# A change to a kernel

A Trainium2 kernel in raw Bass. Each change is traced through the code before it is run; then its result is given, and at the end why.

## The inputs

From the reference program:

~~~python
D_MODEL = 1024
BATCH = 1
SEQ = 512
DEPTH = 1
CHUNK = 128
RET_HEADS = 4
RET_DK = 128
RET_DV = 256
RET_QK_W = RET_HEADS * RET_DK
RET_V_W = RET_HEADS * RET_DV
SGU_GROUPS = 4
SGU_W = 1024
SGU_GW = SGU_W // SGU_GROUPS
D_FF = 2816
CONV_W = 3
ROPE_BASE = 10000.0
EPS = 1e-6
IN_SPLITS = (RET_QK_W, RET_QK_W, RET_V_W, RET_V_W, SGU_W, SGU_W, D_MODEL, D_MODEL)
IN_W = sum(IN_SPLITS)
HEAD_DIM = 64
A_HEADS = 8
A_KV_HEADS = 2
IDX_HEADS = 8
IDX_DIM = 64
TOPK_MAX = 256
B_HEADS = 8
B_KV_HEADS = 2
WINDOW = 128
Q_BLOCK = 128
D_FF_2 = 4 * D_MODEL
ROPE_THETA = 10000.0
RMS_EPS = 1e-6
LN_EPS = 1e-6
A_Q = A_HEADS * HEAD_DIM
A_KV = A_KV_HEADS * HEAD_DIM
IDX_Q = IDX_HEADS * IDX_DIM
B_Q = B_HEADS * HEAD_DIM
B_KV = B_KV_HEADS * HEAD_DIM
SPLIT_SIZES = (A_Q, A_KV, A_KV, IDX_Q, IDX_DIM, IDX_HEADS, B_Q, B_KV, B_KV, D_MODEL, D_MODEL)
D_IN = sum(SPLIT_SIZES)
_drawn_inputs = setup_inputs
def setup_inputs(seed=0):
    out = dict(first_inputs(seed))
    for name, value in second_inputs(seed + 1).items():
        if name != "x":
            out[name + "_2"] = value
    return out
def setup_inputs(seed=0):
    import zlib
    import numpy as np
    out = dict(_drawn_inputs(seed))
    spreads = {}
    factors = {'sgu_ln_b': 3.733,
     'b_spatial': 4.121,
     'conv_b': 3.042,
     'attn_norm_w_2': 8.0,
     'idx_k_norm_w_2': 8.0,
     'idx_k_norm_b_2': 8.0,
     'sinks_2': 41.012,
     'mlp_norm_w_2': 4.093,
     'final_norm_w_2': 8.05}
    for name, (base, spread) in spreads.items():
        noise = np.random.default_rng([zlib.crc32(name.encode()), seed]).standard_normal(out[name].shape)
        drawn = base * np.exp(spread * noise) if base else spread * noise
        out[name] = __import__('jax').numpy.asarray(drawn.astype(out[name].dtype))
    for name, factor in factors.items():
        out[name] = (out[name] * factor).astype(out[name].dtype)
    return out
~~~

## The kernel

This version passes the check below. Parts that the changes do not touch are left out, as marked.

~~~python
import concourse.bass as bass
from concourse import mybir
from contextlib import ExitStack
P = 128
D = 1024
S = 512
NT = S // P
KT = D // P
RET_H, RET_DK, RET_DV = 4, 128, 256
SGU_G = 4
FF = 2816
FB = FF // P
FF2 = 4096
HD = 64
HEADS, KV_HEADS = 8, 2
TOPK = min(256, S // 4)
EPS = 1e-6
NEG = -1.0e30
LOWEST = -3.0e38
STRIP = (2 * NT - 1) * P
IN1_G = 2 * RET_H * RET_DK + RET_H * RET_DV
IN1_U = IN1_G + RET_H * RET_DV
# ... lines 23 to 31 left out
IB_W = IN2_BQ - IN2_IQ2
PAIRS = 2 * NT * HEADS
TILE = [0, 1, 2, 3, 3, 2, 1, 0]
HEAD = [0, 4, 1, 5, 2, 6, 3, 7]
GA_IN = 7
GA_PARTS = 4 * (KT - GA_IN)
PARTS = [2 + 4 * n for n in range(GA_PARTS)] + [23 + n * 11 // 13 for n in range(13)] + [34, 34, 35]
A_T_AT = [2, 3, 4, 5, 6]
def part_of(n):
    if n < GA_PARTS:
        return 0, GA_IN + n // 4, n % 4, 4
    n -= GA_PARTS
    return 1, n // 2, n % 2, 2
def pair(kind, p):
    return [(kind, 2 * p), (kind, 2 * p + 1)] if 0 <= p < PAIRS // 2 else []
# ... lines 47 to 63 left out
def in_order(rank):
    return [e for step in ATTENTION for e in sorted(step, key=rank)]
def later(kind, ranks):
    steps = [[] for _ in range(len(ATTENTION) + 1)]
    for p, step in enumerate(ATTENTION):
        for e in sorted(step, key=lambda e: ranks[p % 2].get(e[0], 4)):
            steps[p + (e[0] == kind)].append(e)
    return [e for p, step in enumerate(steps)
            for e in sorted(step, key=lambda e: 3 if e[0] == kind else ranks[p % 2].get(e[0], 4))]
def has_ticket(kind, n):
    if kind == "part":
        return part_of(n)[2] == part_of(n)[3] - 1
    return kind not in ("values", "sums", "o_split")
ATTENTION = attention_steps()
EVENTS = [e for step in ATTENTION for e in step]
ACT_EVENTS = in_order(lambda e: {"logits": 0, "probs_T": 1, "out_T": 2, "o_split": 4}.get(e[0], 3))
DVE_EVENTS = later("out_T", {0: {"logits": 0, "probs_T": 1, "sums": 2}, 1: {"probs_T": 0, "sums": 1, "logits": 2}})
TICKETED = [e for e in EVENTS if has_ticket(*e)]
RETENTION = [("scores", 0), ("scores", 1), ("values", 0), ("scores", 2), ("values", 1),
             ("scores", 3), ("values", 2), ("values", 3)]
TICKETS = [("h1", 8), ("qkvg", 8), ("conv_cols", 1), ("spatial_T", 1), ("vg", 12), ("qk_T", 8), ("g_end", 4), ("ret", 24), ("sv", 8),
# ... lines 85 to 90 left out
UNITS = [("qkvg", 12), ("sv", 4), ("u", 4), ("a_ret", 4), ("y_ret", 4), ("a_sgu", 4), ("y_sgu", 4),
# ... lines 92 to 94 left out
def starts(parts):
    at, out = 0, {}
    for name, n in parts:
        out[name] = at
        at += n
    return out, at
T0, N_TICKETS = starts(TICKETS)
ROTATING, COLUMN_BANK, VALUES_BANK = 5, 5, 6
PROBS_B, PROBS_A = 8, 8
LATE_COLUMNS = ((1, KT - 2), (1, KT - 1))
def banks():
    out, rotating = [], 0
    for t in range(N_TICKETS):
        n = t - T0["attention"]
        if not 0 <= n < len(TICKETED):
            out.append(t % 8)
        elif TICKETED[n][0] == "part" and part_of(TICKETED[n][1])[:2] not in LATE_COLUMNS:
            out.append(COLUMN_BANK)
        else:
            out.append(rotating % ROTATING)
            rotating += 1
    return out
BANK = banks()
TURN = [BANK[:t].count(BANK[t]) for t in range(N_TICKETS)]
U0, N_UNITS = starts(UNITS)
UNIT = 2048
GIVEN = [0, *range(U0["out1"], N_UNITS)]
JOINT = {phase: U0[phase] + n - 2 for phase, n in (("out1", 4), ("down1", FB // 2), ("out2", 4))}
NEXT = {"out1": "up1", "down1": "kv_iq", "out2": "up2"}
def slot_tables():
    slot, free = {u: u % 2 for u in range(N_UNITS)}, {u: u for u in range(N_UNITS)}
    for phase, u in JOINT.items():
        slot[u], slot[u + 1] = (phase, 0), u % 2
        free[u], free[u + 1] = u - 1, u
        if phase in NEXT:
            slot[u + 2], slot[u + 3] = (u + 1) % 2, (phase, 1)
            free[u + 2], free[u + 3], free[u + 4] = u + 1, u + 1, u + 3
    return slot, free
SLOT, FREE = slot_tables()
def raw_count(u):
    return 32 * (u // 2 + u % 2)
def hi_count(u):
    return sum((v in GIVEN) == (u in GIVEN) for v in range(u + 1))
def event(kind, n):
    return T0["attention"] + TICKETED.index((kind, n))
def column_ticket(which, c):
    return event("part", next(n for n in range(len(PARTS)) if part_of(n)[:2] == (which, c) and has_ticket("part", n)))
B_KV = [T0["b_kv_0"], T0["b_kv_0"] + 1, T0["b_kv_1"], T0["b_kv_1"] + 1]
G_B = [T0["g_b_0"], T0["g_b_1"], T0["g_b_2"]] + [T0["g_b_3"] + n for n in range(5)]
G_A = [T0["g_a"] + c for c in range(GA_IN)] + [column_ticket(0, c) for c in range(GA_IN, KT)]
Y_B = [column_ticket(1, c) for c in range(KT)]
OTB_AT = 40
HI_AT = {1: U0["y_b"], GA_PARTS + 1: U0["y_b"] + 1, GA_PARTS + 9: U0["y_a"]}
def completion_order():
    order = list(range(N_TICKETS))
    for phase, h in (("out1", "h2"), ("down1", "h3"), ("out2", "h4")):
        o, h, k = T0[phase], T0[h], T0["kv_iq"]
        after = [o, o + 1, o + 2, o + 3, o + 4, h, h + 1, o + 5, o + 6, h + 2, h + 3, o + 7]
        if phase == "down1":
            after += [k, h + 4, h + 5, k + 1, h + 6, h + 7, k + 2, k + 3]
        for n, t in enumerate(after):
            order[t] = o + n
    return order
ORDER = completion_order()
FF2_Q = FF2 // 1024
PRODUCTS = ("A11 B11", "A12 B21", "S1 T1", "S2 T2", "S4 B22", "S3 T3", "A22 T4")
LOADS = ("B11", "B21", "B12", "B22")
CHAIN = {0: "a", 1: "b", 2: "c", 3: "a", 4: "c", 5: "a", 6: "a"}
OPENS = (0, 1, 2)
TO_X = ((0, 0), (0, 0), (2, 1), (0, 1), (0, 1), (2, 1), (2, 0))
VECTOR_LOW = (2, 3, 5, 6)
BETWEEN = (("up", 0), ("down", 0), ("down", 1), ("up", 1), ("down", 2), ("down", 3), ("up", 2), ("down", 4), ("down", 5),
           ("up", 3), ("down", 6))
def second_mlp():
    up = [[("up", q, j) for j in range(4)] for q in range(FF2_Q)]
    down = [[("down", q, n) for n in range(7)] for q in range(FF2_Q)]
    out = up[0][2:]
    for q in range(FF2_Q - 1):
        out += [up[q + 1][n] if kind == "up" else down[q][n] for kind, n in BETWEEN]
    return out + down[FF2_Q - 1]
STREAM = second_mlp()
AT = {step: v for v, step in enumerate(STREAM)}
RAW_SLOTS, W_SLOTS, A_SLOTS = 5, 3, 3
def low_count(v):
    by_vector = [kind == "down" and n in VECTOR_LOW for kind, _, n in STREAM]
    return by_vector[v], by_vector[:v + 1].count(by_vector[v])
def raw_places():
    free = [(None, s) for s in range(RAW_SLOTS)]
    place, turn, after, used = {}, {}, {}, [0] * RAW_SLOTS
    for v, (kind, q, j) in enumerate(STREAM):
        names = [j] if kind == "up" else LOADS if j == 0 else ()
        for name in names:
            freed, s = free.pop(0)
            used[s] += 1
            place[kind, q, name], turn[kind, q, name], after[kind, q, name] = s, used[s], freed
        if kind == "up":
            free.append((v, place[kind, q, j]))
        elif j >= 3:
            free.append((v, place[kind, q, {3: "B11", 4: "B22", 5: "B12", 6: "B21"}[j]]))
    return place, turn, after
PLACE, RAW_TURN, RAW_AFTER = raw_places()
HELD = {"B11": "B11", "B21": "B21", "B12": "B12", "B22": "B22", "T1": "B11", "T2": "B11", "T3": "B12", "T4": "B21"}
ADDS = ("T1", "T2", "T3", "T4")
TOKEN_SUMS = ("S3", "S1", "S2", "S4")
def tail_banks():
    out = []
    for kind, q, j in STREAM:
        for k in range(2):
            if kind == "up":
                out.append((2 + 2 * (j % 2) if q == 0 else 2 if j == 0 else 6 * (q % 2)) + k)
            else:
                out.append({"a": 6 * (q % 2), "b": 2, "c": 4}[CHAIN[j]] + k)
    return out
TAIL_BANK = tail_banks()
class Count:
    def __init__(self, engine, sem):
        self.engine, self.sem, self.n = engine, sem, 0
    def up(self, instruction):
        instruction.then_inc(self.sem, 1)
        self.n += 1
    def wait(self):
        if self.n:
            self.engine.wait_ge(self.sem, self.n)
    def take(self, n=1):
        self.n += n
        self.engine.wait_ge(self.sem, self.n)
def two_blocks(nc: bass.Bass, a, out: bass.AP):
    f32 = mybir.dt.float32
    f32r = mybir.dt.float32r
    ALU = mybir.AluOpType
    ACT = mybir.ActivationFunctionType
    ctx = ExitStack()
    with ctx:
        BASE = (nc.sbuf_base + 31) // 32 * 32
        KB = 1024
        def at(name, shape, offset, dt=f32):
            return nc.alloc_sbuf_tensor_at(name, shape, dt, offset=int(BASE + offset))
# ... lines 232 to 247 left out
        A = small0 + 3776 + 832
# ... lines 249 to 343 left out
        spare = {(phase, n): [at(f"{part}_{phase}_{n}", [P, UNIT], A + k * KB, f32r)
                              for part, k in zip(("spare_hi", "spare_lo"), pair)]
                 for phase, pairs in spare_at.items() for n, pair in enumerate(pairs)}
        def tail_raw_of(v):
            kind, q, j = STREAM[v]
            name = j if kind == "up" else HELD[PRODUCTS[j].split()[1]]
            return tail_raw[PLACE[kind, q, name]]
        def tail_slot(v):
            s = U0["up2"] % 2
            return [(w_hi[:, s, :], w_lo[:, s, :]), (tail_hi3[:, :], tail_lo3[:, :]),
                    (w_hi[:, 1 - s, :], w_lo[:, 1 - s, :])][v % W_SLOTS]
        def tokens_of(q, name):
            if name == "S3":
                return s3[:, :, :]
            k, t = {"A11": (0, 0), "S2": (0, 0), "A12": (1, 0), "S4": (1, 0), "A21": (0, 1), "S1": (0, 1),
                    "A22": (1, 1)}[name]
            return f2[q % 2][:, 4 * k:4 * k + 4, t * S // 2:(t + 1) * S // 2]
        def probs_of(s):
            return probs_b[:, s % PROBS_B, :] if s < NT * HEADS else probs_a[:, s % PROBS_A, :]
        def slot_of(u):
            s = SLOT[u]
            return (w_hi[:, s, :], w_lo[:, s, :]) if s in (0, 1) else [tile[:, :] for tile in spare[s]]
        ps = ctx.enter_context(nc.psum_tensor("ps", [P, 8, S], f32))
        def sem(name):
            return ctx.enter_context(nc.semaphore(name))
# ... lines 369 to 413 left out
        gated = sem("gated")
        f_hi_made = sem("f_hi_made")
        f_made = sem("f_made")
        ik_stats = sem("ik_stats")
        ik_rms = sem("ik_rms")
        i_rotated = sem("i_rotated")
        b_rotated = sem("b_rotated")
        a_rotated = sem("a_rotated")
        probs_made = sem("probs_made")
        sigmoids_made = sem("sigmoids_made")
        sinks_arg = sem("sinks_arg")
        sinks_exp = sem("sinks_exp")
        ri_made = sem("ri_made")
        o_made = sem("o_made")
        oTa_made = sem("oTa_made")
        values_made = [sem(f"values_made{g}") for g in range(KV_HEADS)]
        tail_loaded = [sem(f"tail_loaded{s}") for s in range(RAW_SLOTS)]
        tail_hi = sem("tail_hi")
        tail_low = [sem("tail_low_pool"), sem("tail_low_dve")]
        tail_started = sem("tail_started")
        tail_ready = sem("tail_ready")
        tail_taken = sem("tail_taken")
        weights_added = sem("weights_added")
        tokens_added = sem("tokens_added")
        squared = sem("squared")
        a_hi_made = sem("a_hi_made")
        a_lo_made = sem("a_lo_made")
        out_made = sem("out_made")
        stored = sem("stored")
        def bank(t):
            return ps[:, BANK[t], :]
        def await_psum(engine, t, i=0):
            engine.wait_ge(psum_ready, i * 8 + (ORDER[t] + 1))
        def await_evacuated(engine, t, i=0):
            engine.wait_ge(evacuated[BANK[t]], i + (TURN[t] + 1))
        def await_loaded(engine, kind, q, name):
            engine.wait_ge(tail_loaded[PLACE[kind, q, name]], 32 * RAW_TURN[kind, q, name])
        def await_low(engine, v):
            by_vector, n = low_count(v)
            engine.wait_ge(tail_low[by_vector], n)
        block = ctx.enter_context(nc.Block())
        @block.sync
        def _(sp):
            def load(u, src, k, i=0, per=0):
                if u >= 2 or per:
                    sp.wait_ge(unit_split, i * (2 * per) + 2 * (u - 1))
                if len(src.shape) == 4:
                    dst = raw[:, u % 2, :].rearrange("p (k h n) -> p k h n", k=k, h=2)
                    parts = [(dst[:, :, h, :], src[:, :, h, :]) for h in range(2)]
                else:
                    dst = raw[:, u % 2, 0:k * src.shape[2]].rearrange("p (k n) -> p k n", k=k)
                    parts = [(dst[:, h:h + k // 2, :], src[:, h:h + k // 2, :]) for h in (0, k // 2)]
                for h, (part, of) in enumerate(parts):
                    sp.dma_start(part, of).then_inc(raw_loaded[u % 2] if u or per else first_loaded[h], 16)
            def load_heads(u, src):
                sp.wait_ge(unit_split, 2 * (u - 1))
                dst = raw[:, u % 2, :].rearrange("p (k n) -> p k n", k=4)
                for g in range(KV_HEADS):
                    of = src[g * 4 * HD:(g + 1) * 4 * HD, :].rearrange("(k p) n -> p k n", p=HD)
                    sp.dma_start(dst[g * HD:(g + 1) * HD, :, :], of).then_inc(raw_loaded[u % 2], 16)
            def load_x(t):
                sp.dma_start(x[:, t, :], a["x"][0, t * P:(t + 1) * P, :]).then_inc(x_loaded[t], 16)
            load_x(0)
            load_x(1)
            def rows(name):
                return a[name].rearrange("(k p) n -> p k n", p=P)
            def wide(name, c, n=512):
                w = rows(name)
                return [w[:, h * 4:h * 4 + 4, c:c + n] for h in range(2)]
# ... lines 483 to 507 left out
            def narrow(phase, name, c, n=4):
                for j in range(n):
                    load(U0[phase] + j, rows(name)[:, :, c + j * 256:c + j * 256 + 256], KT)
# ... lines 511 to 515 left out
            def long(phase, name, n, row0=0):
                w = rows(name)
                with sp.Fori(0, n // 2) as i:
                    for j in range(2):
                        load(U0[phase] + j, w[:, bass.ds(i * 4 + (row0 + 2 * j), 2), :], 2, i, 2)
                if n % 2:
                    load(U0[phase] + n - 1, w[:, row0 + 2 * n - 2:row0 + 2 * n, :], 2)
# ... lines 523 to 529 left out
            def load_wide2(phase, c, n=512):
                for h, src in enumerate(wide("w_in2", c, n)):
                    load(U0[phase] + h, src, 4)
# ... lines 533 to 580 left out
        def _(pool):
            def split(u, i=0, n=UNIT):
                s = u % 2
                hi, lo = slot_of(u)
                given = u in GIVEN
                if not given:
                    pool.wait_ge(raw_loaded[s], i * 32 + raw_count(u))
                    if u >= 2:
                        pool.wait_ge(unit_started, i * 2 + FREE[u])
                    nc.gpsimd.tensor_tensor(hi[:, 0:n], raw[:, s, 0:n], zero.broadcast_to([P, n]),
                                            ALU.add).then_inc(unit_hi, 1)
                pool.wait_ge(hi_given if given else unit_hi, i * 2 + hi_count(u))
                for half in range(2):
                    c = slice(half * n // 2, (half + 1) * n // 2)
                    nc.gpsimd.tensor_tensor(lo[:, c], raw[:, s, c], hi[:, c].bitcast(f32),
                                            ALU.subtract).then_inc(unit_split, 1)
            def split_all(u, end):
                if u % 2:
                    split(u)
                    u += 1
                with pool.Fori(0, (end - u) // 2) as i:
                    for s in range(2):
                        split(u + s, i)
                if (end - u) % 2:
                    split(end - 1)
            nc.gpsimd.memset(zero, 0.0).then_inc(zero_set, 1)
            pool.wait_ge(zero_set, 1)
            pool.wait_ge(hi_given, 1)
            pool.wait_ge(unit_split, 1)
            half = slice(UNIT // 2, UNIT)
            nc.gpsimd.tensor_tensor(w_lo[:, 0, half], raw[:, 0, half], w_hi[:, 0, half].bitcast(f32),
                                    ALU.subtract).then_inc(unit_split, 1)
            split(1)
            split_all(2, U0["out1"])
            for u in range(U0["out1"], U0["up1"]):
                split(u)
            split_all(U0["up1"] + 2, JOINT["down1"])
            for u in range(JOINT["down1"], U0["kv_iq"]):
                split(u)
            split_all(U0["g_b"] + 2, U0["out2"])
            for u in range(U0["out2"], U0["up2"]):
                split(u)
            for v in range(len(STREAM)):
                if low_count(v)[0]:
                    continue
                hi, lo = tail_slot(v)
                pool.wait_ge(tail_hi, v + 1)
                nc.gpsimd.tensor_tensor(lo[:, 0:UNIT // 2], tail_raw_of(v)[:, 0:UNIT // 2],
                                        hi[:, 0:UNIT // 2].bitcast(f32), ALU.subtract)
                nc.gpsimd.tensor_tensor(lo[:, UNIT // 2:UNIT], tail_raw_of(v)[:, UNIT // 2:UNIT],
                                        hi[:, UNIT // 2:UNIT].bitcast(f32), ALU.subtract).then_inc(tail_low[0], 1)
        @block.tensor
        def _(pe):
            h_in = Count(pe, h_made)
            def claim(t, i=0):
                if TURN[t]:
                    pe.wait_ge(evacuated[BANK[t]], i + TURN[t])
            def three(dst, a_hi, a_lo, b_hi, b_lo, start, stop, onto=False):
                first = nc.tensor.matmul(dst, a_hi, b_hi, start=start, stop=False, skip_group_check=onto)
                nc.tensor.matmul(dst, a_hi, b_lo, start=False, stop=False, skip_group_check=onto)
                return first, nc.tensor.matmul(dst, a_lo, b_hi, start=False, stop=stop, skip_group_check=onto)
            def weights(u, k, n, i=0, per=0, wait=True):
                if wait:
                    pe.wait_ge(unit_split, i * (2 * per) + 2 * (u + 1))
                pair = slot_of(u + per)
                return [w[:, 0:k * n].rearrange("p (k n) -> p k n", k=k) for w in pair]
# ... lines 647 to 665 left out
            def column(u, t, k, n, c, r_hi, r_lo, i=0, per=0, ready=None):
                hi, lo = weights(u, k, n, i, per, wait=c == 0)
                claim(t, i)
                for kk in range(k):
                    if ready:
                        ready(kk)
                    cc = slice(c * P, (c + 1) * P)
                    first, last = three(bank(t), hi[:, kk, cc], lo[:, kk, cc], r_hi[:, kk, :],
                                        r_lo[:, kk, :], kk == 0, kk == k - 1)
                    if c == 0 and kk == 0:
                        first.then_inc(unit_started, 1)
                last.then_inc(psum_ready, 1)
            def unit_T(u, t, k, n, r_hi, r_lo, i=0, per=0, ready=None):
                for c in range(n // P):
                    column(u, t + c, k, n, c, r_hi, r_lo, i, per, None if c else ready)
            def h1_transposes(tt, half):
                h_in.take()
                transposes(T0["h1"] + 4 * half + tt, [h_rows[:, 4 * half + n, tt * P:(tt + 1) * P] for n in range(4)])
# ... lines 684 to 758 left out
            def long(phase, n, l_hi, l_lo, ready, after=None):
                for j in range(n - 2):
                    unit_L(U0[phase] + j, T0[phase], 2 * j, l_hi, l_lo, j == 0, False, ready)
                if phase in JOINT:
                    last_two_L(U0[phase] + n - 2, T0[phase], 2 * n - 4, l_hi, l_lo, ready, after)
                else:
                    for j in range(n - 2, n):
                        unit_L(U0[phase] + j, T0[phase], 2 * j, l_hi, l_lo, False, j == n - 1, ready)
            def transposes(t, blocks, width=P):
                claim(t)
                for n, src in enumerate(blocks):
                    k = src.shape[0]
                    last = nc.tensor.transpose(ps[:, BANK[t], n * width:n * width + width], src, ident[0:k, 0:k])
                last.then_inc(psum_ready, 1)
            def h_transposes(phase, tt):
                h_in.take()
                for half in range(2):
                    transposes(T0[phase] + 2 * tt + half,
                               [h_rows[:, 4 * half + n, tt * P:(tt + 1) * P] for n in range(4)])
            def warm(t, n):
                for _ in range(n):
                    nc.tensor.matmul(bank(t), idle[:, 0:P], idle[:, P:P + S], start=True, stop=True)
            def await_h(phase, tt):
                for half in range(2):
                    await_evacuated(pe, T0[phase] + 2 * tt + half)
            def narrow(phase, r_hi, r_lo, ready=None):
                for j in range(4):
                    unit_T(U0[phase] + j, T0[phase] + 2 * j, KT, 256, r_hi, r_lo, ready=ready if j == 0 else None)
            def wide(phase, n=512):
                for h in range(2):
                    unit_N(U0[phase] + h, T0[phase], 4, n, 4 * h, h == 0, h == 1)
            def table_transposes():
                pe.wait_ge(tables_loaded, 16 * 9)
                transposes(T0["conv_cols"], [conv_rows[:, n, :] for n in range(4)], 2 * FB)
                transposes(T0["spatial_T"], [spatial[:, g, :] for g in range(SGU_G)])
# ... lines 794 to 874 left out
            def head_pairs(src, tt, t):
                transposes(t, [src[:, tt, r * P:(r + 1) * P] for r in range(4)])
            def await_tickets(base, n):
                for t in range(base, base + n):
                    await_evacuated(pe, t)
            def index_scores(tt):
                n = (tt + 1) * P
                for h in range(HEADS):
                    t = T0[f"index{tt}"] + h
                    claim(t)
                    r = slice(HD * (h % 2), HD * (h % 2) + HD)
                    nc.tensor.matmul(ps[:, BANK[t], 0:n], qT_a[r, h // 2, tt * P:(tt + 1) * P], kT_a[r, 0:n],
                                     start=True, stop=True).then_inc(psum_ready, 1)
            def gb_column(c):
                column(U0["g_b"] + c // 2, G_B[c], KT, 256, c % 2, hT_hi, hT_lo)
# ... lines 890 to 950 left out
            def swa_value(kb, g):
                return bkv[:, kb, P + g * HD:P + (g + 1) * HD]
            def dsa_value(kb, g):
                return kn[:, kb, P + g * HD:P + (g + 1) * HD]
# ... lines 955 to 1013 left out
            def claim_tail(e):
                b = TAIL_BANK[e]
                if b in TAIL_BANK[:e]:
                    pe.wait_ge(tail_taken, max(n for n in range(e) if TAIL_BANK[n] == b) + 1)
                else:
                    pe.wait_ge(evacuated[b], BANK.count(b))
                return ps[:, b, :]
            def up2_unit(v):
                hi, lo = [w.rearrange("p (k n) -> p k n", k=KT) for w in tail_slot(v)]
                await_low(pe, v)
                for c in range(2):
                    dst = claim_tail(2 * v + c)
                    cc = slice(c * P, (c + 1) * P)
                    for kk in range(KT):
                        first, last = three(dst, hi[:, kk, cc], lo[:, kk, cc], hT_hi[:, kk, :], hT_lo[:, kk, :],
                                            kk == 0, kk == KT - 1)
                        if c == 0 and kk == 0:
                            first.then_inc(tail_started, 1)
                    last.then_inc(tail_ready, 1)
# ... lines 1033 to 1051 left out
        FIRST_ACT = [("square", 0), ("square", 1), ("high", 0), ("hT", 0, 0), ("high", 1), ("high", 2), ("square", 2),
                     ("hT", 1, 0), ("square", 3), ("hT", 2, 0), ("hT", 3, 0)] + [("hT", tt, 1) for tt in range(NT)]
        FIRST_DVE = [("rows", 0, 0), ("low", 0), ("hT", 0, 0), ("low", 1), ("rows", 1, 0), ("rows", 2, 0), ("hT", 1, 0),
                     ("rows", 3, 0), ("hT", 2, 0), ("rows", 0, 1), ("hT", 3, 0), ("rows", 1, 1), ("hT", 0, 1),
                     ("rows", 2, 1), ("hT", 1, 1), ("rows", 3, 1), ("hT", 2, 1), ("hT", 3, 1)]
        STEPS = [("A", 0), ("B", 0), ("A", 1), ("C", 0), ("B", 1), ("A", 2), ("C", 1), ("B", 2),
                 ("A", 3), ("C", 2), ("B", 3), ("C", 3)]
        @block.scalar
        def _(act):
# ... lines 1061 to 1065 left out
            def evacuate(t, dst, func, src=None):
                await_psum(act, t)
                nc.scalar.activation(dst, bank(t) if src is None else src, func).then_inc(evacuated[BANK[t]], 1)
            def give_hi(u, i=0, per=0, started=False, n=UNIT):
                s = u % 2
                act.wait_ge(raw_loaded[s], i * (16 * per) + raw_count(u))
                if started:
                    act.wait_ge(unit_started, FREE[u])
                nc.scalar.activation(slot_of(u)[0][:, 0:n], raw[:, s, 0:n], ACT.Copy).then_inc(hi_given, 1)
            def load_gain(n, src):
                act.dma_start(gain[:, n, :], src.partition_broadcast(P)).then_inc(gains_loaded, 16)
            def root_table():
                step.up(nc.scalar.activation(sq[:, 1:2], eps, ACT.Sqrt))
# ... lines 1079 to 1113 left out
            for which, tt, *part in FIRST_ACT:
# ... lines 1115 to 1123 left out
                elif which == "high":
                    c = slice(UNIT // 2, UNIT) if tt == 2 else slice(tt * UNIT // 4, (tt + 1) * UNIT // 4)
                    act.wait_ge(first_loaded[tt // 2], 16)
                    nc.scalar.activation(w_hi[:, 0, c], raw[:, 0, c], ACT.Copy).then_inc(
                        hi_given if tt == 2 else first_hi, 1)
                else:
# ... lines 1130 to 1136 left out
            def decay_exp(h):
                act.wait_ge(decay_arg, h + 1)
                nc.scalar.activation(decay[:, h % 2, :], decay[:, h % 2, :], ACT.Exp).then_inc(decay_made, 1)
# ... lines 1140 to 1214 left out
            def up_unit(j, i=0):
# ... lines 1216 to 1218 left out
                for c in range(2):
                    await_psum(act, t + c, i)
                    col = i * 4 + (j + c * FB)
                    nc.scalar.activation(taps[:, j % 2, c, :], bank(t + c), ACT.Identity,
                                         bias=conv[:, 3, bass.ds(col, 1)],
                                         scale=conv[:, 1, bass.ds(col, 1)]).then_inc(centre, 1)
                if j or not isinstance(i, int):
                    give_hi(U0["up1"] + j + 2, i, 4)
# ... lines 1227 to 1230 left out
                nc.scalar.activation(f_hi[:, bass.ds(i * 4 + j, 1), :], taps[:, j % 2, 0:1, :],
                                     ACT.Copy).then_inc(f_hi_made, 1)
            for j in range(4):
                up_unit(j)
# ... lines 1235 to 1246 left out
            def evacuate_pairs(t, dst):
                evacuate(t, dst.rearrange("p (r g d) -> p g r d", r=4, g=2), ACT.Copy,
                         bank(t).rearrange("p (g r d) -> p g r d", g=2, r=4))
            def evacuate_T(base, dst):
                for tt in range(NT):
                    evacuate(base + tt, dst[:, :, tt * P:(tt + 1) * P], ACT.Copy,
                             bank(base + tt).rearrange("p (r n) -> p r n", r=4))
            def index_positive(tt):
                n = (tt + 1) * P
                for h in range(HEADS):
                    s = (tt - 1) * HEADS + h
                    t = T0[f"index{tt}"] + h
                    await_psum(act, t)
                    if s >= HEADS:
                        act.wait_ge(hot, 2 * KT + s - HEADS + 1)
                    nc.scalar.activation(relu[:, h, 0:n], ps[:, BANK[t], 0:n],
                                         ACT.Relu).then_inc(evacuated[BANK[t]], 1)
            def evacuate_bkv(tt):
                evacuate(B_KV[tt], bkv[:, tt, :], ACT.Copy, ps[:, BANK[B_KV[tt]], 0:2 * P])
            def gate_b(c):
                evacuate(G_B[c], sig_b[:, c, :], ACT.Sigmoid)
# ... lines 1268 to 1315 left out
            for kind, s in ACT_EVENTS:
# ... lines 1317 to 1334 left out
                elif kind == "probs_T" and s % 2:
# ... lines 1336 to 1338 left out
                    if s >= 4:
                        act.wait_ge(values_made[1], s // 2 - 1)
                    evacuate(t, probs_T[:, s % 4, 0:nk * P], ACT.Copy, ps[:, BANK[t], 0:nk * P])
                elif kind == "out_T":
                    t = event("out_T", s)
                    if s:
                        act.wait_ge(o_made, s)
                    evacuate(t, ri_T[:, :], ACT.Copy)
                elif kind == "o_split":
                    tok = slice(TILE[s] * P, (TILE[s] + 1) * P)
                    act.wait_ge(o_made, s + 1)
                    hi_out.up(nc.scalar.activation(oTa_hi[:, :, tok], oTb[:, :, tok], ACT.Copy))
                elif kind == "a_T":
                    t = event("a_T", s)
                    if s < NT:
                        evacuate(t, qT_a[:, :, s * P:(s + 1) * P], ACT.Copy, bank(t).rearrange("p (r n) -> p r n", r=4))
                    else:
                        evacuate(t, kT_a[:, :], ACT.Copy)
                elif kind == "part":
                    which, c, part, parts = part_of(s)
                    if which == 0 and part == parts - 1:
                        evacuate(G_A[c], sig_a[:, c, :], ACT.Copy)
                    if s in HI_AT:
                        give_hi(HI_AT[s], started=True)
# ... lines 1363 to 1368 left out
            for c in range(KT):
# ... lines 1370 to 1373 left out
                hot_in.take()
                hi_out.up(nc.scalar.activation(m2_hi[:, c, :], sig_a[:, c, :], ACT.Copy))
            root_table()
            for u in range(JOINT["out2"], U0["up2"] + 2):
                give_hi(u, started=True)
            boundary("plain", T0["out2"], T0["h4"])
            def tail_high(v):
                kind, q, j = STREAM[v]
                if kind == "up":
                    await_loaded(act, kind, q, j)
                else:
                    w = PRODUCTS[j].split()[1]
                    if w[0] == "B":
                        await_loaded(act, kind, q, w)
                    else:
                        act.wait_ge(weights_added, 4 * q + ADDS.index(w) + 1)
                if v < 2:
                    act.wait_ge(unit_started, U0["up2"] + 1)
                else:
                    act.wait_ge(tail_started, v - 1)
                nc.scalar.activation(tail_slot(v)[0], tail_raw_of(v), ACT.Copy).then_inc(tail_hi, 1)
            def token_high(v):
                kind, q, n = STREAM[v]
                a_n = 7 * q + n
                name = PRODUCTS[n].split()[0]
                if name[0] == "A":
                    act.wait_ge(squared, 8 * q + (4 if name == "A11" else 8))
                else:
                    act.wait_ge(tokens_added, 4 * q + TOKEN_SUMS.index(name) + 1)
                if a_n >= A_SLOTS:
                    before = AT["down", (a_n - A_SLOTS) // 7, (a_n - A_SLOTS) % 7]
                    act.wait_ge(tail_started, before + 2)
                else:
                    act.wait_ge(tail_started, 1)
                nc.scalar.activation(a_hi[:, a_n % A_SLOTS, :, :], tokens_of(q, name), ACT.Copy).then_inc(a_hi_made, 1)
            def square(v, c):
                kind, q, j = STREAM[v]
                if kind == "up":
                    chunk = f2[q % 2][:, 2 * j + c, :]
                    act.wait_ge(tail_taken, 2 * v + c + 1)
                    nc.scalar.activation(chunk, chunk, ACT.Square).then_inc(squared, 1)
# ... lines 1415 to 1419 left out
            N = len(STREAM)
            for at_v in range(N):
                if at_v:
                    square(at_v - 1, 1)
                if at_v + 2 < N:
                    if STREAM[at_v + 2][0] == "down":
                        token_high(at_v + 2)
                    tail_high(at_v + 2)
                square(at_v, 0)
            root_table()
            for tt in range(2):
# ... lines 1431 to 1436 left out
                rms_out.up(nc.scalar.activation(rms[:, 2 * tt + 1:2 * tt + 2], sq[:, 3:4], ACT.Sqrt,
                                                bias=eps, scale=1.0 / D))
            for half in (1, 0):
                for tt in (2, 3):
# ... lines 1441 to 1452 left out
        def _(dve):
# ... lines 1454 to 1459 left out
            V = nc.vector
            def boundary(kind, tin, tout, post, pre):
                for which, tt in STEPS:
                    c = 2 * tt + (which == "B")
                    tok = slice(tt * P, (tt + 1) * P)
                    if which == "A" and kind == "norm":
# ... lines 1466 to 1477 left out
                        row = x[:, tt, :].rearrange("p (k n) -> p k n", k=KT)
                        V.tensor_tensor(row, row, h_added[:, :, tok], ALU.add).then_inc(x_added, 1)
                    elif which == "A" and kind == "plain":
                        for half in range(2):
                            t = tin + 2 * tt + half
                            cc = slice(half * 512, half * 512 + 512)
                            await_psum(dve, t)
                            V.tensor_tensor(x[:, tt, cc], bank(t), x[:, tt, cc], ALU.add).then_inc(evacuated[BANK[t]], 1)
                    elif which == "B":
                        rms_in.take()
# ... lines 1488 to 1495 left out
                    elif which == "C":
                        for half in range(2):
# ... lines 1498 to 1500 left out
                            V.tensor_tensor(hT_lo[dst], bank(t).rearrange("p (k n) -> p k n", k=4),
                                            hT_hi[dst].bitcast(f32), ALU.subtract).then_inc(evacuated[BANK[t]], 1)
            def low(u, n=UNIT):
                hi, lo = slot_of(u)
                dve.wait_ge(hi_given, hi_count(u))
                for c in (slice(0, n // 2), slice(n // 2, n)):
                    V.tensor_tensor(lo[:, c], raw[:, u % 2, c], hi[:, c].bitcast(f32),
                                    ALU.subtract).then_inc(unit_split, 1)
# ... lines 1509 to 1565 left out
            last_rope = [step]
            def rope(src, dst, heads, half, table, tt, tmp, tile_of, count):
                n = heads * 2 * half
                view = [P, heads, 2, half]
# ... lines 1570 to 1589 left out
            def decay_args(h):
                if h:
                    dve.wait_ge(decay_arg, h)
                step.up(V.tensor_scalar(decay[:, h % 2, :], distance[:, :], 0.0, lg[:, h:h + 1], ALU.max, ALU.mult))
                step.up(V.tensor_scalar(decay[:, 2, :], distance[:, :], 0.0, gm[0][:, 4 + h:5 + h], ALU.min, ALU.mult))
                step.wait()
                V.tensor_tensor(decay[:, h % 2, :], decay[:, h % 2, :], decay[:, 2, :], ALU.add).then_inc(decay_arg, 1)
            decay_args(0)
            decay_args(1)
# ... lines 1599 to 1651 left out
            for tt in range(NT):
# ... lines 1653 to 1656 left out
                step.wait()
                V.tensor_tensor(sv[:, tt, :], sv[:, tt, :], gain[:, 1, :], ALU.add).then_inc(sv_normed, 1)
            for tt in range(NT):
                for half in range(2):
# ... lines 1661 to 1665 left out
            def y_low(c):
                hi_in.take()
                lo_out.up(V.tensor_tensor(yT_lo[:, c, :], uT[:, c, :], yT_hi[:, c, :].bitcast(f32), ALU.subtract))
            dve.wait_ge(spatial_b_loaded, 16)
            for c in range(KT):
                t = T0["mix"] + c
                await_psum(dve, t)
                V.tensor_tensor(mix_t[:, c % 2, :].rearrange("p (n q) -> p n q", n=NT),
                                bank(t).rearrange("p (n q) -> p n q", n=NT),
                                spatial_b[:, None, c // 2, :].broadcast_to([P, NT, P]),
                                ALU.add).then_inc(evacuated[BANK[t]], 1)
                await_evacuated(dve, t)
                await_evacuated(dve, T0["u"] + c)
# ... lines 1679 to 1682 left out
            def gate(t, gates, g_ticket, c):
                await_psum(dve, t)
                await_evacuated(dve, g_ticket)
                V.tensor_tensor(gates[:, c, :], bank(t), gates[:, c, :], ALU.mult).then_inc(evacuated[BANK[t]], 1)
            def gate_and_merge(base, gates, other, merged, g_tickets, hi, lo, other_tickets, late=None):
                def low(c):
                    hi_in.take()
                    lo_out.up(V.tensor_tensor(lo[:, c, :], merged[:, c, :], hi[:, c, :].bitcast(f32), ALU.subtract))
# ... lines 1691 to 1700 left out
            def columns(phase):
                return [T0[phase] + c for c in range(KT)]
# ... lines 1703 to 1709 left out
            def up_unit(j, i=0):
                t = T0["up1"] + 2 * j
                for c in range(2):
# ... lines 1713 to 1715 left out
                    V.scalar_tensor_tensor(tap[:, 1:S], ps[:, BANK[t + c], 0:S - 1], conv[:, 0, bass.ds(col, 1)],
                                           tap[:, 1:S], ALU.mult, ALU.add).then_inc(left, 1)
                    dve.wait_ge(left, i * 8 + (2 * j + c + 1))
                    V.scalar_tensor_tensor(tap[:, 0:S - 1], ps[:, BANK[t + c], 1:S], conv[:, 2, bass.ds(col, 1)],
                                           tap[:, 0:S - 1], ALU.mult, ALU.add).then_inc(evacuated[BANK[t + c]], 1)
                dve.wait_ge(gelu_made, i * 4 + (j + 1))
                await_evacuated(dve, t + 1, i)
# ... lines 1723 to 1771 left out
            def index_score(tt):
                n = (tt + 1) * P
                sc = score[tt]
                for h in range(HEADS):
                    await_evacuated(dve, T0[f"index{tt}"] + h)
                    w = ib[:, tt, 256 + HD + h:257 + HD + h]
                    if h == 0:
# ... lines 1779 to 1832 left out
            for kind, s in DVE_EVENTS:
                turn, h = s // HEADS, HEAD[s % HEADS]
                if kind == "logits":
# ... lines 1836 to 1848 left out
                    if s % HEADS == HEADS - 1 and not branch:
                        await_evacuated(dve, t)
                        V.tensor_tensor(sink_e[:, turn % 2, :], nm[:, turn % 2, :], sink, ALU.add).then_inc(sinks_arg, 1)
                    k = s - OTB_AT - 1
                    if 0 <= k < NT:
# ... lines 1854 to 1902 left out
            def take(v, k):
# ... lines 1904 to 1912 left out
                else:
# ... lines 1914 to 1916 left out
                    dve.wait_ge(tail_ready, e + 1)
                    V.tensor_tensor(row, ps[:, TAIL_BANK[e], :], row, ALU.add).then_inc(tail_taken, 1)
            def raw_part(q, name):
                return tail_raw[PLACE["down", q, HELD[name]]]
            def weight_sum(q, name):
                out = raw_part(q, name)
                if name == "T1":
                    await_loaded(dve, "down", q, "B11")
                    await_loaded(dve, "down", q, "B12")
                    await_low(dve, AT["down", q, 0])
                    made = V.tensor_tensor(out, raw_part(q, "B12"), out, ALU.subtract)
                elif name == "T2":
                    await_loaded(dve, "down", q, "B22")
                    await_low(dve, AT["down", q, 2])
                    made = V.tensor_tensor(out, raw_part(q, "B22"), out, ALU.subtract)
                elif name == "T3":
                    await_loaded(dve, "down", q, "B22")
                    dve.wait_ge(weights_added, 4 * q + 1)
                    made = V.tensor_tensor(out, raw_part(q, "B22"), out, ALU.subtract)
                else:
                    await_low(dve, AT["down", q, 1])
                    dve.wait_ge(weights_added, 4 * q + 2)
                    made = V.tensor_tensor(out, out, raw_part(q, "T2"), ALU.subtract)
                made.then_inc(weights_added, 1)
            def token_sum(q, name):
# ... lines 1942 to 1947 left out
                elif name == "S1":
                    dve.wait_ge(squared, 8 * q + 8)
                    dve.wait_ge(tokens_added, 4 * q + 1)
                    made = V.tensor_tensor(out, out, tokens_of(q, "A22"), ALU.add)
                elif name == "S2":
                    dve.wait_ge(tokens_added, 4 * q + 2)
# ... lines 1954 to 1960 left out
            def token_low(v):
                kind, q, n = STREAM[v]
                a_n = 7 * q + n
                dve.wait_ge(a_hi_made, a_n + 1)
                V.tensor_tensor(a_lo[:, a_n % A_SLOTS, :, :], tokens_of(q, PRODUCTS[n].split()[0]),
                                a_hi[:, a_n % A_SLOTS, :, :].bitcast(f32), ALU.subtract).then_inc(a_lo_made, 1)
            def weight_low(v):
                hi, lo = tail_slot(v)
                dve.wait_ge(tail_hi, v + 1)
                V.tensor_tensor(lo, tail_raw_of(v), hi.bitcast(f32), ALU.subtract).then_inc(tail_low[1], 1)
            N = len(STREAM)
            for at_v in range(N - 1):
                if at_v:
                    take(at_v - 1, 1)
                kind, q, n = STREAM[at_v]
                coming = next((c for c in range(FF2_Q) if AT["down", c, 0] - at_v in (1, 2)), None)
                if kind == "down" and n < 2:
                    token_sum(q, TOKEN_SUMS[2 + n])
                if coming is not None:
                    token_sum(coming, TOKEN_SUMS[2 - (AT["down", coming, 0] - at_v)])
                nearest = STREAM[at_v + 1]
                if nearest[0] == "down" and 2 <= nearest[2] <= 4:
                    weight_sum(nearest[1], ADDS[nearest[2] - 1])
                if at_v + 2 < N and STREAM[at_v + 2][0] == "down":
                    token_low(at_v + 2)
                    if low_count(at_v + 2)[0]:
                        weight_low(at_v + 2)
                if coming is not None and AT["down", coming, 0] - at_v == 1:
                    weight_sum(coming, "T1")
                take(at_v, 0)
            def root(tt):
                rms_in.take()
                r = rstd[:, 2 * tt + 1:2 * tt + 2]
                step.up(V.reciprocal(r, rms[:, 2 * tt + 1:2 * tt + 2]))
                step.wait()
                return r
            def final_gain(tt, half):
                cc = slice(half * S, half * S + S)
                step.up(V.tensor_tensor(out_rows[:, tt, cc], x[:, tt, cc], gain[:, 1, cc], ALU.mult))
            take(N - 2, 1)
            for tt in range(2):
                V.scalar_tensor_tensor(out_rows[:, tt, :], x[:, tt, :], root(tt), gain[:, 1, :],
                                       ALU.mult, ALU.mult).then_inc(out_made, 1)
            dve.wait_ge(tail_taken, 2 * N - 2)
            for tt in (2, 3):
                final_gain(tt, 1)
            dve.wait_ge(tail_squares, 2)
            V.tensor_scalar(tail_eps, tail_sq[:, 2:4], 1.0 / D, EPS, ALU.mult, ALU.add).then_inc(tail_bias, 1)
            for k in range(2):
                take(N - 1, k)
# ... lines 2011 to 2018 left out
_INS = {"x": "x", "g_pre_mix": "g_pre_mix", "w_in": "w_in", "ret_decay_logit": "ret_decay_logit",
# ... lines 2020 to 2027 left out
_LAYERED = {"attn_norm", "w_in2", "ik_norm_w", "ik_norm_b", "w_branch_a", "w_branch_b", "w_out2",
            "mlp_norm", "w_up2", "w_down2"}
def _tables(np):
    def rope(half):
        inv = (1.0 / (10000.0 ** (np.arange(half, dtype=np.float64) / half))).astype(np.float32)
        ang = np.arange(S, dtype=np.float32)[:, None] * inv[None, :]
        c, s = np.cos(ang.astype(np.float64)), np.sin(ang.astype(np.float64))
        t = np.stack([c, -s, s], axis=1).astype(np.float32)
        return np.ascontiguousarray(t.reshape(NT, P, 3, half).transpose(1, 0, 2, 3))
    q, k = np.arange(P)[:, None], np.arange(P)[None, :]
    band = np.concatenate([np.where(k > q, 0.0, NEG), np.where(k <= q, 0.0, NEG)], axis=1)
    distance = np.arange(STRIP)[None, :] - (NT - 1) * P - np.arange(P)[:, None]
    return {"rope1": rope(RET_DK // 2), "rope2": rope(HD // 2), "band": band.astype(np.float32),
            "distance": distance.astype(np.float32), "ident": np.eye(P, dtype=np.float32)}
def kernel(**inputs):
# ... lines 2043 to 2048 left out
    def declare(name, array):
        arrays[f"in_{name}"] = array
        a[name] = nc.dram_tensor(f"in_{name}", array.shape, _mybir.dt.from_np(array.dtype),
                                 kind="ExternalInput").ap()
# ... lines 2053 to 2058 left out
    out = nc.dram_tensor("out", (1, S, D), _mybir.dt.float32, kind="ExternalOutput").ap()
# ... lines 2060 to 2063 left out
~~~

## The check

Each version is built for the chip and then run in the instruction-level simulator with its race detector on. The run must end, and the outputs must be finite and agree with the reference within bounds. A version can fail by a data race, a semaphore race, a deadlock, NaN or inf, wrong values, a read of memory that it has not written, or a refusal by the build. The simulator fills memory that was never written with NaN and refuses most reads of bytes that still belong to an earlier tile. The race detector takes semaphore waits and drains, with what follows from them, as order. Queue order serves between TensorE's matmuls and transposes, except in the row-tile case below; on another engine it does not order a compute instruction's write after an earlier compute instruction's read, whatever the distance. It also counts as data races, when nothing orders them, two engines on one PSUM bank and 32-partition quadrant, reads included; two matmuls from different row tiles of one tiling mode into one bank and quadrant; and two Pool instructions in which different Q7 cores both read or both write the same 16 partitions, the cores being counted from each operand's start partition. A wait on an engine's compute instruction covers its earlier compute instructions. Most reads of SBUF or PSUM bytes last written under another tensor's name are refused, padding included.

## Change 1, to the kernel above

~~~diff
--- before.py
+++ after.py
@@ -176,8 +176,10 @@
 AT = {step: v for v, step in enumerate(STREAM)}
 RAW_SLOTS, W_SLOTS, A_SLOTS = 5, 3, 3
 def low_count(v):
-    by_vector = [kind == "down" and n in VECTOR_LOW for kind, _, n in STREAM]
-    return by_vector[v], by_vector[:v + 1].count(by_vector[v])
+    maker = [2 if kind == "up" else 1 if n in VECTOR_LOW else 0 for kind, _, n in STREAM]
+    if maker[v] == 2:
+        return 2, len([w for w in range(v % W_SLOTS, v + 1, W_SLOTS) if maker[w] == 2])
+    return maker[v], maker[:v + 1].count(maker[v])
 def raw_places():
     free = [(None, s) for s in range(RAW_SLOTS)]
     place, turn, after, used = {}, {}, {}, [0] * RAW_SLOTS
@@ -430,6 +432,8 @@
         tail_loaded = [sem(f"tail_loaded{s}") for s in range(RAW_SLOTS)]
         tail_hi = sem("tail_hi")
         tail_low = [sem("tail_low_pool"), sem("tail_low_dve")]
+        tail_low_dma = [sem(f"tail_low_dma{s}") for s in range(W_SLOTS)]
+        tail_negated = sem("tail_negated")
         tail_started = sem("tail_started")
         tail_ready = sem("tail_ready")
         tail_taken = sem("tail_taken")
@@ -449,8 +453,11 @@
         def await_loaded(engine, kind, q, name):
             engine.wait_ge(tail_loaded[PLACE[kind, q, name]], 32 * RAW_TURN[kind, q, name])
         def await_low(engine, v):
-            by_vector, n = low_count(v)
-            engine.wait_ge(tail_low[by_vector], n)
+            maker, n = low_count(v)
+            if maker == 2:
+                engine.wait_ge(tail_low_dma[v % W_SLOTS], 32 * n)
+            else:
+                engine.wait_ge(tail_low[maker], n)
         block = ctx.enter_context(nc.Block())
         @block.sync
         def _(sp):
@@ -621,9 +628,16 @@
             for u in range(U0["out2"], U0["up2"]):
                 split(u)
             for v in range(len(STREAM)):
-                if low_count(v)[0]:
+                maker, n = low_count(v)
+                if maker == 1:
                     continue
                 hi, lo = tail_slot(v)
+                if maker == 2:
+                    pool.wait_ge(tail_negated, [w for w in range(v + 1) if STREAM[w][0] == "up"].index(v) + 1)
+                    for half in range(2):
+                        c = slice(half * UNIT // 2, (half + 1) * UNIT // 2)
+                        pool.dma_start(lo[:, c], tail_raw_of(v)[:, c], accum_op=ALU.add).then_inc(tail_low_dma[v % W_SLOTS], 16)
+                    continue
                 pool.wait_ge(tail_hi, v + 1)
                 nc.gpsimd.tensor_tensor(lo[:, 0:UNIT // 2], tail_raw_of(v)[:, 0:UNIT // 2],
                                         hi[:, 0:UNIT // 2].bitcast(f32), ALU.subtract)
@@ -1392,6 +1406,10 @@
                 else:
                     act.wait_ge(tail_started, v - 1)
                 nc.scalar.activation(tail_slot(v)[0], tail_raw_of(v), ACT.Copy).then_inc(tail_hi, 1)
+                if kind == "up":
+                    act.wait_ge(tail_hi, v + 1)
+                    nc.scalar.activation(tail_slot(v)[1], tail_slot(v)[0].bitcast(f32), ACT.Copy,
+                                         scale=-1.0).then_inc(tail_negated, 1)
             def token_high(v):
                 kind, q, n = STREAM[v]
                 a_n = 7 * q + n
@@ -1983,7 +2001,7 @@
                     weight_sum(nearest[1], ADDS[nearest[2] - 1])
                 if at_v + 2 < N and STREAM[at_v + 2][0] == "down":
                     token_low(at_v + 2)
-                    if low_count(at_v + 2)[0]:
+                    if low_count(at_v + 2)[0] == 1:
                         weight_low(at_v + 2)
                 if coming is not None and AT["down", coming, 0] - at_v == 1:
                     weight_sum(coming, "T1")
~~~

### Trace

**Step 1. The diff in its order.**
- `low_count`: `by_vector` becomes a three-valued `maker`: 2 for every "up", 1 for a "down" in `VECTOR_LOW`, 0 for other downs. Maker 2 counts only units of the same `v % W_SLOTS`.
- Semaphores: three `tail_low_dma{s}` and one `tail_negated`.
- `await_low`: maker 2 waits `tail_low_dma[v % 3]` at `32 * n`; the others wait `tail_low[maker]`.
- Pool tail loop: an "up" gets two accumulating DMAs, raw added onto `lo`, each +16.
- ACT `tail_high`: for "up", a self-wait on `tail_hi`, then `lo = -hi`, +1 on `tail_negated`.
- DVE loop: `weight_low` only when the maker equals 1.

**Step 2. Counts of makers 0 and 1.** `STREAM` starts with `up[0][2:]`, 2 entries, then three times the 11 entries of `BETWEEN`, then 7 downs: 42 in all, 14 of them ups. The start is v0 up(0,2), v1 up(0,3), v2 up(1,0), v3 down(0,0), v4 down(0,1), v5 up(1,1), v6 down(0,2), v7 down(0,3), v8 up(1,2). For v3 the maker is 0, count 1. Pool passes v0, v1, v2 through the DMA branch, which does not touch `tail_low[0]`, so v3's increment is the first. v4 gives 2. v6 is maker 1, count 1, and `weight_low(6)` raises `tail_low[1]` to 1. For an up, the old test `if low_count(at_v + 2)[0]` would now be true, but it stands under `STREAM[at_v + 2][0] == "down"` and is compared with 1. The last, v41 = down(3,6), is maker 1 and is made by DVE when at_v = 39. These counts agree.

**Step 3. Counts of maker 2.** Slot 0: v0 gives n=1 (32). v3, v6 are downs and add nothing. Slot 1: v1 gives n=1; v4 is down; v7 is down. Slot 2: v2 gives 1, v5 gives 2 (64), v8 gives 3 (96). Pool issues two DMAs of +16 for each up on `tail_low_dma[v % W_SLOTS]`, so slot 2 holds 32, 64, 96 after them. A wait for the full sum needs both halves complete.

Can a later unit's increments fill in for an earlier one's, which is the Trainium skill's DMA warning about two DMAs in flight on one semaphore? Take v2 and v5. v5's DMAs follow `tail_negated`, whose ACT instruction follows `act.wait_ge(tail_started, 4)`. That fourth increment is unit 3's first matmul, which PE reaches only after unit 2's `await_low`, hence after 32 on slot 2. So the 32 increments of v2 precede every increment of v5. Two halves of one unit share the semaphore, but only their sum is awaited. No semaphore race comes from these lines.

**Step 4. The negation's input and ordering.** `tail_hi` rises once per `tail_high(v)`, in v order; `act.wait_ge(tail_hi, v + 1)` thus waits for the `hi` write just ahead and covers the read after write on ACT. The value is the instruction already issued by the same queue, so it cannot block itself. The calls for v=0 and 1 are in left-out lines 1415 to 1419; the loop printed calls 2 to 41 in order. `tail_negated` is awaited at list index + 1: v0→1, v1→2, v2→3, v5→4, v8→5, in ACT's order too.

**Step 5. Is `lo` free when ACT writes it?** The writer used to be Pool, after `tail_hi`. Now ACT writes after the same waits that guard `hi`. For v5: `tail_started >= 4` means unit 3's first matmul completed; matmuls complete in program order, so unit 2's reads of slot 2's `lo` are over. The accumulation into that slot for v2 was awaited by PE before that. For v0 the slot is `w_lo[:, s, :]`, s = `U0["up2"] % 2`. By `slot_tables`, this is the slot of the last out2 unit, as `slot[u + 1] = u % 2`. `unit_started >= U0["up2"] + 1` puts unit `U0["up2"]` after it. v2 takes the other slot, used by that first up2 unit; `tail_started >= 1` is later in PE order. v1 takes `tail_lo3`, whose placement is left out; Pool's former write had no wait beyond ACT's `tail_hi`, and ACT now holds the knowledge behind it.

**Step 6. The accumulate itself.** Its destination bytes were last written by ACT under the same tile, and its source is `tail_raw_of(v)`, awaited by ACT with `await_loaded`. Both facts reach Pool through `tail_negated`. No other instruction writes `lo` before PE's await. The halves are `[:, 0:1024]` and `[:, 1024:2048]`: disjoint, so the warning about an accumulate beside another access of its bytes does not bite. No destination element repeats. The value is -hi + raw, the same difference as the subtraction, with `-hi` exact in the rounded format.

Is it legal? The Trainium skill ties both accumulate and cast to DMAs issued from GpSimd, and says a float32r destination always casts. The issuing engine is Pool. It does not say that the two combine badly. A row is 1024 elements, under the 2048 of the accumulate unit. Whether the builder accepts the pair is not shown.

**Step 7. Is raw overwritten under the DMA read?** Slot v0's raw is freed by `free.append((v, ...))`, and the reload waits inside `load_tail`, which is left out. If it uses `await_low(sp, freed)`, the new branch waits for the DMA's full 32. The hunk alters `await_low` centrally, but this line cannot be seen. `weight_sum` rewrites only down slots, waiting for `await_low(dve, AT["down", q, 0])` and similar, all makers 0 or 1, whose counts were checked.

**Step 8. Does PE still see `hi`?** For an up, PE waits only for the low part: DMA complete → Pool waited `tail_negated` → ACT waited `tail_hi`. The chain covers the write.

**Step 9. Cycles.** Pool's wait for v0 waits on ACT's `tail_negated`; ACT's negation needs itself, the raw load, and PE: `unit_started` for v0 and v1, unit v-2 after that. PE's unit v-2 needs Pool's earlier entries. At v=41, a down, nothing new is waited for. No cycle closes. `pool.dma_start` is asynchronous, and the later Pool subtractions write other slots or wait through `tail_hi`.

**Step 10. Resources.** Four semaphores are added; the total cannot be formed. Software descriptors need the SBUF carveout; the offsets and the construction of `nc` are in left-out lines, so a clash cannot be read off.

**Step 11. Weighing.** No printed line yields a fault. The riskiest new access is the accumulating DMA reading and rewriting `lo`: closed before by `pool.wait_ge(tail_negated, ...)` and after by `engine.wait_ge(tail_low_dma[v % W_SLOTS], 32 * n)`. The residual doubts are a build refusal over accumulation into float32r or descriptor space, and the unseen wait in `load_tail`. The forecast is a pass.

Verdict before the run: it passes the check (chance of passing: 68 in 100).

### Result

The version passed the check. It also gave the right result on a Trainium2 chip.

## Why change 1 passed

A near version failed with a semaphore race:

~~~text
SemaphoreRace: PE (I-6922) waits for semaphore $182 tail_low_dma >= 32, which can be met by Pool (I-755) (incremented it to 16), Pool (I-756) (incremented it to 32) and also by Pool (I-758) (incremented it to 48), Pool (I-759) (incremented it to 64): on hardware the wait may pass after either.
~~~

From that version to this one:

~~~diff
--- before.py
+++ after.py
@@ -178,4 +178,6 @@
 def low_count(v):
     maker = [2 if kind == "up" else 1 if n in VECTOR_LOW else 0 for kind, _, n in STREAM]
+    if maker[v] == 2:
+        return 2, len([w for w in range(v % W_SLOTS, v + 1, W_SLOTS) if maker[w] == 2])
     return maker[v], maker[:v + 1].count(maker[v])
 def raw_places():
@@ -430,5 +432,6 @@
         tail_loaded = [sem(f"tail_loaded{s}") for s in range(RAW_SLOTS)]
         tail_hi = sem("tail_hi")
-        tail_low = [sem("tail_low_pool"), sem("tail_low_dve"), sem("tail_low_dma")]
+        tail_low = [sem("tail_low_pool"), sem("tail_low_dve")]
+        tail_low_dma = [sem(f"tail_low_dma{s}") for s in range(W_SLOTS)]
         tail_negated = sem("tail_negated")
         tail_started = sem("tail_started")
@@ -452,5 +455,8 @@
         def await_low(engine, v):
             maker, n = low_count(v)
-            engine.wait_ge(tail_low[maker], 32 * n if maker == 2 else n)
+            if maker == 2:
+                engine.wait_ge(tail_low_dma[v % W_SLOTS], 32 * n)
+            else:
+                engine.wait_ge(tail_low[maker], n)
         block = ctx.enter_context(nc.Block())
         @block.sync
@@ -628,8 +634,8 @@
                 hi, lo = tail_slot(v)
                 if maker == 2:
-                    pool.wait_ge(tail_negated, n)
+                    pool.wait_ge(tail_negated, [w for w in range(v + 1) if STREAM[w][0] == "up"].index(v) + 1)
                     for half in range(2):
                         c = slice(half * UNIT // 2, (half + 1) * UNIT // 2)
-                        pool.dma_start(lo[:, c], tail_raw_of(v)[:, c], accum_op=ALU.add).then_inc(tail_low[2], 16)
+                        pool.dma_start(lo[:, c], tail_raw_of(v)[:, c], accum_op=ALU.add).then_inc(tail_low_dma[v % W_SLOTS], 16)
                     continue
                 pool.wait_ge(tail_hi, v + 1)
~~~

The easiest place to break is PE's wait for an up unit's low part. Each up adds two DMAs of +16, and a DMA's increments arrive in pieces while others are in flight. The DMA skill page says an intermediate value does not tell which bytes landed, and asks for one semaphore per in-flight slot.

The near version had a single `sem("tail_low_dma")`. Its first wait for 32 could be met by I-755 and I-756, or by I-758 and I-759. These pairs are likely units v0 and v1; nothing orders v1's DMAs after v0's have landed.

Here `tail_low_dma[v % W_SLOTS]` separates v0, v1 and v2. Units that share a semaphore lie at least three apart. For v5, ACT waits `act.wait_ge(tail_started, v - 1)`, that is 4. Unit 3's first matmul comes after PE's `await_low` on v2, so slot 2 has reached 32 before v5's DMAs are issued. The two halves of one unit share a semaphore safely, since only their full sum `32 * n` is awaited.

Because `n` now counts per slot, the wait on `tail_negated` takes the up index instead. It orders ACT's write of -hi before each accumulate.

The trace in hindsight. The forecast was right. Step 3 decided it: counts per slot, and v5's DMAs behind PE's wait on v2. Its remark covers the race that the near version met. Step 4 (calls for v0 and v1), step 5 (place of `tail_lo3`) and step 7 (the wait in `load_tail`) rested on left-out lines. Steps 6 and 10 left open the float32r accumulate, the semaphore total and descriptor space. The passing build and simulator run settle legality and fit and show no race in those hidden parts; the separate chip run gave right values.

To carry over. When a compute instruction is replaced by DMAs that count on a semaphore, check that each wait takes the full sum, and that each later DMA on that semaphore is ordered after the earlier wait, or after the increments which that wait counts; otherwise a semaphore per in-flight slot is needed.
